# A change to a kernel

A Trainium2 kernel in Tile. Each change is traced through the code before it is run; then its result is given, and at the end why.

## The inputs

From the reference program:

~~~python
D_MODEL = 1024
BATCH = 1
SEQ = 1024
DEPTH = 1
DEC_BATCH = 8
DEC_SEQ = 8
PAST_LEN = 8192
PAGE_SIZE = 128
SSD_EXPAND = 2
SSD_WIDTH = SSD_EXPAND * D_MODEL
SSD_HEAD_DIM = 64
SSD_HEADS = SSD_WIDTH // SSD_HEAD_DIM
SSD_GROUPS = 8
SSD_HEADS_PER_GROUP = SSD_HEADS // SSD_GROUPS
SSD_STATE = 128
SSD_CONV = 4
SSD_CHUNK = 128
SSD_CONV_DIM = SSD_WIDTH + 2 * SSD_GROUPS * SSD_STATE
S5_WIDTH = D_MODEL
S5_GROUP_SIZE = 16
S5_GROUPS = S5_WIDTH // S5_GROUP_SIZE
S5_STATE = 64
DT_MIN = 0.001
DT_MAX = 0.1
NORM_EPS = 1e-6
PROJ_SIZES = (SSD_WIDTH, SSD_CONV_DIM, SSD_HEADS, S5_WIDTH, S5_WIDTH, D_MODEL, D_MODEL)
PROJ_DIM = sum(PROJ_SIZES)
kernel_name = 'hybrid_ssd_s5_gated_decode_step'
_first_inputs = setup_inputs
_narrow_inputs = setup_inputs
~~~

The reference program's inputs, by name, type and shape:

~~~text
x_prompt: float32 [1, 1024, 1024]
x_sample: float32 [8, 8, 1024]
state_conv: float32 [1, 8, 3, 4096]
state_ssm: float32 [1, 8, 32, 64, 128]
state_s5_re: float32 [1, 8, 64, 64]
state_s5_im: float32 [1, 8, 64, 64]
norm_w: float32 [1, 1024]
w_in: float32 [1, 1024, 10272]
conv_w: float32 [1, 4, 4096]
conv_b: float32 [1, 4096]
dt_bias: float32 [1, 32]
A_log: float32 [1, 32]
D_ssd: float32 [1, 32]
ssd_norm_w: float32 [1, 2048]
w_down_ssd: float32 [1, 2048, 1024]
lam_re: float32 [1, 64, 64]
lam_im: float32 [1, 64, 64]
log_dt: float32 [1, 64]
B_re: float32 [1, 64, 64, 16]
B_im: float32 [1, 64, 64, 16]
C_re: float32 [1, 64, 16, 64]
C_im: float32 [1, 64, 16, 64]
D_s5: float32 [1, 1024]
w_glu: float32 [1, 1024, 1024]
b_glu: float32 [1, 1024]
w_down_s5: float32 [1, 1024, 1024]
w_out: float32 [1, 1024, 1024]
final_norm_w: float32 [1024]
~~~

## The kernel

This version passes the check below. Parts that the changes do not touch are left out, as marked.

~~~python
import math
from contextlib import ExitStack
import numpy as np
import concourse.bacc as bacc
import concourse.bass as bass
import concourse.tile as tile
from concourse import mybir
from concourse.bass_utils import run_bass_kernel_spmd
F32 = mybir.dt.float32
F32R = mybir.dt.float32r
I32 = mybir.dt.int32
AF = mybir.ActivationFunctionType
ALU = mybir.AluOpType
MUL, ADD, SUB, MAX, MIN = ALU.mult, ALU.add, ALU.subtract, ALU.max, ALU.min
P = 128
TOK = 1088
BLOCKS = ((0, 512), (512, 288), (800, 288))
HALF, QTR = 544, 272
RAW = 4
RATE_S5, RATE_SSD = 1.45, 1.5
WARM = 8
EPS = 1e-6
NOSYNC = mybir.DependencyInfo(mybir.DependencyClass.NoSync, mybir.DependencyReason.DATA)
NEG = -1e30
W_GLU, W_DS5, W_DSSD, W_OUT = 80, 88, 96, 112
C_ID, C_TRI, C_NEG, C_STRI, C_SNEG, C_SBLK, C_SB8, C_EYE, C_ONE, C_R4 = 0, 128, 256, 384, 448, 512, 576, 584, 600, 728
NCONST = 732
K_NW, K_CW, K_CB, K_SNW, K_BG, K_DS, K_D5, K_DTB, K_AL, K_FW = 0, 8, 136, 168, 184, 192, 208, 216, 248, 280
NPACK = 288
class Ordered:
    def __init__(self, tc, engine):
        self.tc, self.engine, self.last = tc, engine, None
    def __getattr__(self, name):
        f = getattr(self.engine, name)
        def call(*args, **kw):
            ins = f(*args, **kw).ins
            if self.last is not None:
                self.tc.add_manual_dep(ins, self.last.name, NOSYNC, reason="order")
            self.last = ins
        return call
class Kernel:
    def __init__(self, ctx, tc, a):
        self.ctx, self.tc, self.a, self.nc = ctx, tc, a, tc.nc
        self.n = 0
        self.pe = Ordered(tc, tc.nc.tensor)
        self.sync0 = Ordered(tc, tc.nc.sync)
        self.side = []
        self.credit = 0.0
    def pool(self, name, side=None, **kw):
        p = self.tc.tile_pool(name=name, bufs=1, side=side, reuse_waits="tile", **kw)
        return p
    def name(self, s):
        self.n += 1
        return f"{s}_{self.n}"
    def t(self, pool, shape, tag, bufs=1, dt=F32):
        return pool.tile(shape, dt, tag=tag, bufs=bufs, name=self.name(tag))
    def mm(self, *args, **kw):
        self.pe.matmul(*args, **kw)
    def tr(self, *args):
        self.pe.transpose(*args)
    def psum(self, tag):
        bufs = {"d": 3, "t": 2, "y": 2, "s": 1}[tag]
        return self.pp.tile([P, 512], F32, tag=tag, bufs=bufs, name=self.name("ps" + tag))
    def rsqrt_steps(self, pool, v, shape, tag, V):
        y = self.t(pool, shape, tag + "y")
        w = self.t(pool, shape, tag + "w")
        V.tensor_scalar(y.bitcast(I32), v.bitcast(I32), 1, None, op0=ALU.logical_shift_right)
        yield y
# ... lines 69 to 72 left out
        for _ in range(3):
# ... lines 74 to 78 left out
            yield y
    def rsqrt(self, pool, v, shape, tag, V=None):
        for y in self.rsqrt_steps(pool, v, shape, tag, V or self.nc.vector):
            pass
        return y
    def weights(self, idx, sync=None, S=None, V=None, width=P):
        nc = self.nc
        raw = self.t(self.wp, [P, 8, width], "raw", 2)
        hi = self.t(self.wp, [P, 8, width], "whi", 2, F32R)
        lo = self.t(self.wp, [P, 8, width], "wlo", 2, F32R)
        (sync or nc.sync).dma_start(raw, self.a["wt"][idx] if idx is not None else self.a["wdt"])
        if S is None:
            self.split((hi, lo, raw), nc.scalar, nc.vector)
        return hi, lo, raw
    @staticmethod
    def split(w, S, V):
        hi, lo, raw = w
        S.copy(hi, raw)
        V.tensor_tensor(lo, raw, hi.bitcast(F32), op=SUB)
    def dense(self, idx, xh, xl, evac, width=P, blocks=BLOCKS, w=None):
        wh, wl, _ = w or self.weights(idx, width=width)
        n = 8
        for bi, (b0, nb) in enumerate(blocks):
            ps = self.psum("d")
            for k in range(n):
                for j, (l, m) in enumerate(((wh, xh), (wl, xh), (wh, xl))):
                    self.mm(ps[:width, :nb], l[:, k % 8], m[k][:, b0:b0 + nb],
                            start=k == 0 and j == 0, stop=k == n - 1 and j == 2)
            evac(bi, b0, nb, ps[:width, :nb])
            yield
    def drive(self, main, rate=0.0):
        for _ in main:
            self.credit += rate
            while self.credit >= 1:
                self.credit -= 1
                self.stage()
    def stage(self):
        while self.side:
            try:
                next(self.side[0])
                return True
            except StopIteration:
                self.side.pop(0)
        return False
    def flush(self):
        while self.stage():
            pass
        self.credit = 0.0
    def cmul(self, E, tmp, shape, ore, oim, ar, ai, br, bi, tag="cm"):
        for o, x, y, op in ((ore, br, bi, SUB), (oim, bi, br, ADD)):
            t1 = self.t(tmp, shape, tag + "1")
            t2 = self.t(tmp, shape, tag + "2")
            E.tensor_tensor(t1, ar, x, op=MUL)
            E.tensor_tensor(t2, ai, y, op=MUL)
            E.tensor_tensor(o, t1, t2, op=op)
    def setup(self):
        nc, ctx = self.nc, self.ctx
        self.cp = ctx.enter_context(self.pool("const", side="left"))
        self.wp = ctx.enter_context(self.pool("weights", side="left"))
        self.sg = ctx.enter_context(self.pool("stage", side="left"))
        self.pp = ctx.enter_context(self.pool("psum", space=bass.MemoryType.PSUM))
        self.dp = ctx.enter_context(self.tc.tile_pool(name="dram", bufs=1, space=bass.MemoryType.DRAM))
        self.cn = self.t(self.cp, [P, NCONST], "cn")
        self.pk = self.t(self.cp, [P, NPACK], "pk")
        cn = self.cn
        self.ident = cn[:, C_ID:C_ID + P]
        self.tri = cn[:, C_TRI:C_TRI + P]
        self.neg = cn[:, C_NEG:C_NEG + P]
        self.ones = cn[:, C_ONE:C_ONE + P]
        self.d = {}
        for nm, sh in (("cs", [32, TOK]), ("yz", [16, P, TOK]), ("ssq", [8, TOK]), ("rs", [8, TOK]),
                       ("sz5", [8, P, TOK]), ("ta", [8, P, TOK]), ("tb", [8, P, TOK]), ("mb", [8, P, TOK])):
            self.d[nm] = [self.dp.tile(sh[1:], F32, tag=f"{nm}{i}", name=f"d_{nm}{i}") for i in range(sh[0])] \
                if len(sh) == 3 else self.dp.tile(sh, F32, tag=nm, name=f"d_{nm}")
    def zt(self):
        return self.t(self.sg, [P, 512], "zt", 3)
    def norm_in(self, tiles, dst):
        nc, a, pk = self.nc, self.a, self.pk
        V, S, G = Ordered(self.tc, nc.vector), Ordered(self.tc, nc.scalar), Ordered(self.tc, nc.gpsimd)
        sync = self.sync0
        self.hh = [self.t(self.hp, [P, TOK], f"hh{k}", dt=F32R) for k in range(8)]
        self.hl = [self.t(self.hp, [P, TOK], f"hl{k}", dt=F32R) for k in range(8)]
        ws, bank, raw = {}, {}, {}
        W = HALF // 4
        nw = lambda k: pk[:, K_NW + k:K_NW + k + 1]
        sl = lambda h: slice(HALF * h, HALF * h + HALF)
        part = lambda h, b: slice(HALF * h + QTR * b, HALF * h + QTR * b + QTR)
        def weight(j, cuts=(0, 8)):
            ws[j] = [self.t(self.wp, [P, 8, P], tag, 2, dt) for tag, dt in (("whi", F32R), ("wlo", F32R), ("raw", F32))]
            for k in zip(cuts, cuts[1:]):
                sync.dma_start(ws[j][2][:, slice(*k)], a["wt"][tiles[j]][:, slice(*k)])
                yield
        def weight_split(j, k0, k1):
            wh, wl, wr = (x[:, k0:k1] for x in ws[j])
            S.copy(wh, wr)
            V.tensor_tensor(wl, wr, wh.bitcast(F32), op=SUB)
        def product(j, h, k):
            wh, wl, _ = ws[j]
            for b in range(2):
                if k == 0:
                    bank[j, h, b] = self.psum("tdyddtyd"[4 * h + 2 * (j % 2) + b])
                for i, (l, m) in enumerate(((wh, self.hh), (wl, self.hh), (wh, self.hl))):
                    self.mm(bank[j, h, b][:, :QTR], l[:, k], m[k][:, part(h, b)], start=k + i == 0, stop=k == 7 and i == 2)
        def pair(j, h, lag):
            for k in range(8 + lag):
                if k < 8:
                    product(j, h, k)
                if k >= lag:
                    product(j + 1, h, k - lag)
                for jj, kk in ((j, k), (j + 1, k - lag)):
                    if kk == 7:
                        for b in range(2):
                            ps = bank[jj, h, b][:, :QTR]
                            if jj < RAW:
                                raw[jj, h, b] = self.t(p0, [P, QTR], "z", 12)
                                S.copy(raw[jj, h, b], ps)
                            else:
                                self.silu_evac(dst[jj], HALF * h + QTR * b, ps)
                yield
        def some(g, n):
            for _ in range(n):
                next(g, None)
        with ExitStack() as st:
            p0 = st.enter_context(self.pool("p0", side="left"))
            wu = self.t(p0, [P, P], "wu")
            G.memset(wu, 0.0)
            on = self.t(p0, [P, 32], "on")
            G.memset(on, 1.0)
            acc = [self.psum("s"), None]
            for _ in range(WARM):
                self.mm(acc[0][:, :P], wu, wu, start=True, stop=True)
            xr, sq, half = {}, {}, {}
            rsb = self.t(p0, [P, TOK], "rsb")
            def load(h, k):
                xr[h, k] = self.t(p0, [P, HALF], "x", 16)
                sync.dma_start(xr[h, k], a["xt"][:, k, sl(h)])
            def split_hi(k, h):
                S.activation(self.hh[k][:, sl(h)], xr[h, k], AF.Copy, scale=nw(k))
            def split_lo(k, h):
                V.scalar_tensor_tensor(self.hl[k][:, sl(h)], xr[h, k], nw(k), self.hh[k][:, sl(h)].bitcast(F32), op0=MUL, op1=SUB)
            def square(k, h, E):
                t = sq[h, k] = self.t(p0, [P, HALF], "sq", 6)
                if E is S:
                    S.activation(t, xr[h, k], AF.Square)
                else:
                    E.tensor_tensor(t, xr[h, k], xr[h, k], op=MUL)
            def add(k, h):
                if k == 0 and h:
                    acc[h] = self.psum("s")
                for j in range(4):
                    self.mm(acc[h][32 * j:32 * j + 32, :W], on, sq[h, k][:, W * j:W * j + W], start=k == 0, stop=k == 7)
            def norms(h):
                v = self.t(p0, [P, W], "v", 2)
                V.tensor_scalar(v, acc[h][:, :W], 1.0 / 1024, EPS, op0=MUL, op1=ADD)
                rs = self.rsqrt(p0, v, [P, W], "r", V)
                half[h] = self.t(p0, [P, 4, W], "ex", 2)
                V.tensor_tensor(half[h], rs.unsqueeze(1).to_broadcast([P, 4, W]),
                                self.cn[:, C_R4:C_R4 + 4].unsqueeze(2).to_broadcast([P, 4, W]), op=MUL)
            def spread(h, b):
                ps = self.psum("s")
                self.mm(ps[:, :QTR], self.ones, half[h][:, 2 * b:2 * b + 2].rearrange("p j w -> p (j w)"), start=True, stop=True)
                S.copy(rsb[:, part(h, b)], ps[:, :QTR])
            def gates(h, js):
                for j in js:
                    for b in range(2):
                        z, th = raw[j, h, b], self.t(p0, [P, QTR], "th", 2)
                        G.tensor_tensor(z, z, rsb[:, part(h, b)], op=MUL)
                        S.activation(th, z, AF.Tanh, scale=0.5)
                        V.scalar_tensor_tensor(z, th, 1.0, z, op0=ADD, op1=MUL)
                        sync.dma_start(dst[j][:, part(h, b)], z)
            def finish(h):
                def scale(k):
                    (G if k % 2 else V).tensor_tensor(xr[h, k], xr[h, k], rsb[:, sl(h)], op=MUL)
                scale(0)
                scale(1)
                for k in range(8):
                    if k < 6:
                        scale(k + 2)
                    split_hi(k, h)
                    split_lo(k, h)
                    yield
            w0 = weight(0, (0, 2, 8))
            sync.dma_start(pk[:, :8], a["pk"][:, :8])
            next(w0)
            load(0, 0)
            next(w0)
            load(0, 1)
            some(weight(1), 1)
            for k in range(2, 8):
                load(0, k)
            sync.dma_start(self.cn, a["cn"])
            sync.dma_start(pk[:, 8:], a["pk"][:, 8:])
            for k in range(8):
                load(1, k)
            weight_split(0, 0, 2)
            split_hi(0, 0)
            split_lo(0, 0)
            weight_split(0, 2, 8)
            split_hi(1, 0)
            split_lo(1, 0)
            weight_split(1, 0, 8)
            for k in range(2, 8):
                split_hi(k, 0)
                split_lo(k, 0)
            for k in range(8):
                square(k, 0, S if k in (3, 5, 7) else G)
            for k in range(8):
                split_hi(k, 1)
                split_lo(k, 1)
            for k in range(6):
                square(k, 1, G)
            A = pair(0, 0, 2)
            some(A, 4)
            for k in range(8):
                some(A, 1)
                if k > 1:
                    add(k - 2, 0)
            some(A, 9)
            add(6, 0)
            add(7, 0)
            norms(0)
            some(weight(2), 1)
            some(weight(3), 1)
            A = pair(0, 1, 2)
            for k in range(10):
                some(A, 1)
                if k in (4, 5):
                    spread(0, k - 4)
                if k >= 6:
                    add(2 * k - 12, 1)
                    add(2 * k - 11, 1)
                if k == 6:
                    square(6, 1, S)
                    square(7, 1, S)
            some(A, 9)
            norms(1)
            weight_split(2, 0, 8)
            A = pair(2, 0, 4)
            gates(0, (0, 1))
            some(A, 1)
            weight_split(3, 0, 8)
            for k in range(1, 12):
                some(A, 1)
                if k in (5, 6):
                    spread(1, k - 5)
            some(A, 9)
            gates(1, (0, 1))
            gates(0, (2, 3))
            fA = finish(0)
            A = pair(2, 1, 4)
            for k in range(12):
                some(A, 1)
                some(fA, 1)
            some(A, 9)
            some(weight(4), 1)
            some(weight(5), 1)
            weight_split(4, 0, 8)
            gates(1, (2, 3))
            weight_split(5, 0, 8)
            for _ in finish(1):
                pass
        yield
        for h in range(2):
            yield from pair(4, h, 4)
    def decays(self, p):
        nc, pk, cn = self.nc, self.pk, self.cn
        V, S = nc.vector, nc.scalar
        cp = self.cp
        W = 288
        keep = lambda nm, w=W: self.t(cp, [P, w], nm)
        self.dt, self.ncs, self.dec = keep("dt"), keep("ncs"), keep("dec")
        self.etot, self.etots = keep("etot", 256), keep("etots", 256)
        if True:
            dts = self.t(p, [32, 1115], "xc", 8)
            b1, b2 = (self.t(p, [P, TOK], "ysb", 2) for _ in range(2))
            yield from self.dense(None, self.hh, self.hl,
                                  lambda bi, b0, nb, ps: S.copy(dts[:, b0:b0 + nb], ps), width=32)
            yield
            ps = self.psum("t")
            for c in range(9):
                n = P if c < 8 else 64
                self.tr(ps[:n, c * 32:(c + 1) * 32], dts[:, c * P:c * P + n], self.ident[:32, :32])
            dt = self.dt
# ... lines 362 to 364 left out
            s2, q, da = (b2[:, W * j:W * j + W] for j in range(3))
            nc.gpsimd.memset(v[64:, 256:], 0.0)
            V.tensor_tensor(v3(v)[:, :8], v3(ps[:, :W])[:, :8], bc(K_DTB)[:, :8], op=ADD)
            V.tensor_tensor(v[:64, 256:], ps[:64, 256:W], pk[:64, K_DTB:K_DTB + 32], op=ADD)
# ... lines 369 to 419 left out
    def conv_tile(self, p, idx, mt, out):
        nc = self.nc
        V, S, G = nc.vector, nc.scalar, nc.gpsimd
# ... lines 423 to 426 left out
        def evac(bi, b0, nb, ps):
            if bi < 2:
                S.copy(xp[:, 3 + b0:3 + b0 + nb], ps)
            else:
# ... lines 431 to 436 left out
                W = 1112
# ... lines 438 to 441 left out
                V.scalar_tensor_tensor(xc[:, :W], xp[:, :W], 1.0, xc[:, :W], op0=ADD, op1=MUL)
                out.append(xc)
        yield from self.dense(idx, self.hh, self.hl, evac)
    def gate_tile(self, p, idx, out):
        nc = self.nc
        sz = self.t(p, [P, TOK], "sz", 3)
        out.append(sz)
        def evac(bi, b0, nb, ps):
            th = self.zt()
            nc.scalar.activation(th[:, :nb], ps, AF.Tanh, scale=0.5)
            nc.vector.scalar_tensor_tensor(sz[:, b0:b0 + nb], th[:, :nb], 1.0, ps, op0=ADD, op1=MUL)
        yield from self.dense(idx, self.hh, self.hl, evac)
    def silu_evac(self, dst, b0, ps, sync=None):
        nc, nb = self.nc, ps.shape[1]
        th = self.zt()
        nc.scalar.activation(th[:, :nb], ps, AF.Tanh, scale=0.5)
        nc.vector.scalar_tensor_tensor(th[:, :nb], th[:, :nb], 1.0, ps, op0=ADD, op1=MUL)
        (sync or nc.sync).dma_start(dst[:, b0:b0 + nb], th[:, :nb])
    def silu_out(self, idx, dst):
        yield from self.dense(idx, self.hh, self.hl, lambda bi, b0, nb, ps: self.silu_evac(dst, b0, ps))
    def tanh_out(self, idx, dst):
        nc = self.nc
        def evac(bi, b0, nb, ps):
            th = self.zt()
            nc.scalar.activation(th[:, :nb], ps, AF.Tanh, scale=0.5)
            nc.sync.dma_start(dst[:, b0:b0 + nb], th[:, :nb])
        yield from self.dense(idx, self.hh, self.hl, evac)
    def ssd(self, p, g, xcs, szs):
        nc, a = self.nc, self.a
        V, S, G = nc.vector, nc.scalar, nc.gpsimd
# ... lines 472 to 478 left out
        def prepare(c):
            smp = c == 8
            L = 64 if smp else P
# ... lines 482 to 485 left out
            if smp:
                xs = []
                for src in (x0, x1, Bc, Cc):
                    d = self.t(p, [P, 64], "xsm", 4)
                    G.tensor_copy(d.rearrange("p (b t) -> p b t", t=8),
                                  src[:, 1027:].rearrange("p (b t) -> p b t", t=11)[:, :, :8])
                    xs.append(d)
            else:
                xs = [s[:, cl] for s in (x0, x1, Bc, Cc)]
            pt = self.psum("t")
# ... lines 496 to 498 left out
            m = self.t(p, [P, 4, L], "msk", 2)
            ng = self.cn[:64, C_SNEG:C_SNEG + 64] if smp else self.neg
            V.tensor_tensor(m[:L], ea[:L], ng.unsqueeze(1).to_broadcast([L, 4, L]), op=ADD)
            for h in range(4):
# ... lines 503 to 519 left out
        def outputs(c):
            L, hc, cl, xs, ea, m, bt, xdt, xd, bx = chunk[c]
            smp = c == 8
            if not smp:
# ... lines 524 to 526 left out
                if c == 0:
                    V.tensor_copy(new, sp[:, :256])
                else:
                    V.tensor_tensor(h4(new), h4(state[0]), self.etot[:, hc:hc + 4].unsqueeze(2).to_broadcast([P, 4, 64]), op=MUL)
                    V.tensor_tensor(new, new, sp[:, :256], op=ADD)
# ... lines 532 to 553 left out
        def round_(r):
            L, hc, cl, xs, ea, m, bt, xdt, xd, bx = chunk[8]
            for tag, b in (("s", 4 * r), ("t", 4 * r + 2)):
                sp = self.psum(tag)
                for j in range(2):
                    self.mm(sp[:, 256 * j:256 * j + 256], bx[:, b + j], xd[:64], start=True, stop=True)
                sv = s0[:, b:b + 2].rearrange("p b q -> p (b q)")
                V.tensor_tensor(sv, sv, sp, op=ADD)
        prepare(0)
        yield
        for c in range(9):
            if c < 8:
                prepare(c + 1)
                yield
            outputs(c)
            yield
        for q in range(2):
            V.scalar_tensor_tensor(ys[q], ys[q], 0.5, szs[q], op0=MUL, op1=MUL)
            nc.sync.dma_start(self.d["yz"][2 * g + q], ys[q])
            S.activation(szs[q], ys[q], AF.Square)
        for r in range(2):
            round_(r)
            yield
        nc.sync.dma_start(a["ssm_s"][g], s0)
        ps = self.psum("s")
        for j in range(4):
            for q in range(2):
                self.mm(ps[32 * j:32 * j + 32, :272], self.ones[:, :32], szs[q][:, 272 * j:272 * j + 272], start=q == 0, stop=q == 1)
        r = self.zt()[:, :272]
        S.copy(r, ps[:, :272])
        for j in range(4):
            nc.sync.dma_start(self.d["ssq"][g:g + 1, 272 * j:272 * j + 272], r[32 * j:32 * j + 1])
        yield
    def s5_params(self, p, px):
        nc, a = self.nc, self.a
        V, S, G = nc.vector, nc.scalar, nc.gpsimd
        prm = self.t(p, [P, 3, 32], "prm")
        self.sync0.dma_start(prm, a["s5p"])
        bp = self.t(px, [P, 2, 32, 16], "bp")
        self.sync0.dma_start(bp, a["s5b"])
        self.cp5 = self.t(p, [P, 2, 32, 16], "cp5")
        self.sync0.dma_start(self.cp5, a["s5c"])
        self.st0 = self.t(p, [P, 2, 32, 8], "st0")
        self.sync0.dma_start(self.st0, a["s5s"])
        tm = lambda nm, w=64: self.t(px, [P, w], nm)
        def exp(x, w, nm, want_m1):
            n, e, q = tm(nm + "n", w), tm(nm + "e", w), tm(nm + "q", w)
            V.tensor_scalar(x, x, -87.0, 88.0, op0=MAX, op1=MIN)
            big = 12582912.0 + 127.0
            V.tensor_scalar(n, x, 1.4426950408889634, big, op0=MUL, op1=ADD)
            V.tensor_scalar(e.bitcast(I32), n.bitcast(I32), 23, None, op0=ALU.logical_shift_left)
            V.tensor_scalar(n, n, big, None, op0=SUB)
            V.scalar_tensor_tensor(x, n, -0.693359375, x, op0=MUL, op1=ADD)
            V.scalar_tensor_tensor(x, n, 2.12194440e-4, x, op0=MUL, op1=ADD)
            V.tensor_scalar(q, x, 1.0 / 40320, None, op0=MUL)
            for c in (5040, 720, 120, 24, 6, 2):
                V.scalar_tensor_tensor(q, q, 1.0 / c, x, op0=ADD, op1=MUL)
            V.scalar_tensor_tensor(q, q, 1.0, x, op0=ADD, op1=MUL)
            V.tensor_tensor(q, q, e, op=MUL)
            m1 = None
            if want_m1:
                m1 = tm(nm + "m", w)
# ... lines 616 to 635 left out
        def reduce(x):
            n = tm("rn", 32)
            V.tensor_scalar(n, x, 1.0 / two_pi, 12582912.0, op0=MUL, op1=ADD)
            V.tensor_scalar(n, n, 12582912.0, None, op0=SUB)
            for c in (c1, c2, c3):
                V.scalar_tensor_tensor(x, n, -c, x, op0=MUL, op1=ADD)
# ... lines 642 to 646 left out
        V.tensor_scalar(h, ang, 0.5, None, op0=MUL)
        V.tensor_tensor(h2, h, h, op=MUL)
# ... lines 649 to 651 left out
        V.scalar_tensor_tensor(sn, sn, 1.0, h, op0=ADD, op1=MUL)
# ... lines 653 to 657 left out
        V.scalar_tensor_tensor(sin, cs, 1.0, sn, op0=ADD, op1=MUL)
        V.tensor_scalar(sin, sin, 2.0, None, op0=MUL)
        V.scalar_tensor_tensor(cm1, sn, -2.0, sn, op0=MUL, op1=MUL)
        V.tensor_scalar(cos, cm1, 1.0, None, op0=ADD)
        yield
        a_re, a_im = tm("a_re"), tm("a_im")
        V.tensor_tensor(a_re, mag, cos, op=MUL)
        V.tensor_tensor(a_im, mag, sin, op=MUL)
# ... lines 666 to 669 left out
        V.tensor_tensor(den, lr, lr, op=MUL)
        V.tensor_tensor(t2, li, li, op=MUL)
        V.tensor_tensor(den, den, t2, op=ADD)
# ... lines 673 to 677 left out
        cf = tm("cf")
        self.cmul(V, px, [P, 32], cf[:, :32], cf[:, 32:], m_re, a_im[:, :32], il[:, :32], il[:, 32:])
        b3 = lambda x, n=16: x.unsqueeze(2).to_broadcast([P, 32, n])
        yield
        self.bb = self.t(p, [P, 2, 32, 16], "bb")
        self.cmul(V, px, [P, 32, 16], self.bb[:, 0], self.bb[:, 1], b3(cf[:, :32]), b3(cf[:, 32:]), bp[:, 0], bp[:, 1])
        yield
        ap = self.ap = self.t(p, [P, 2, 32, 9], "ap")
# ... lines 686 to 690 left out
        for lo, n in ((1, 1), (2, 2), (4, 3)):
            self.cmul(V, px, [P, 32, n], ap[:, 0, :, lo + 1:lo + 1 + n], ap[:, 1, :, lo + 1:lo + 1 + n],
                      ap[:, 0, :, 1:1 + n], ap[:, 1, :, 1:1 + n], b3(ap[:, 0, :, lo], n), b3(ap[:, 1, :, lo], n))
        yield
# ... lines 695 to 704 left out
        for n in (1, 2, 4, 8):
            self.cmul(V, px, [P, 32, n], e1[:, 0, :, n:2 * n], e1[:, 1, :, n:2 * n], e1[:, 0, :, :n], e1[:, 1, :, :n],
                      b3(e1[:, 0, :, n - 1], n), b3(e1[:, 1, :, n - 1], n))
        yield
# ... lines 709 to 711 left out
        for lo, hi, n, o in ((1, 1, 1, 2), (1, 2, 1, 3), (2, 2, 1, 4), (1, 4, 3, 5)):
            self.cmul(V, px, [P, 32, n], e16[:, 0, :, o:o + n], e16[:, 1, :, o:o + n], e16[:, 0, :, lo:lo + n], e16[:, 1, :, lo:lo + n],
                      b3(e16[:, 0, :, hi], n), b3(e16[:, 1, :, hi], n))
        self.fin = self.t(p, [P, 2, 32, 9], "fin")
    def u_tile(self, p, i):
        nc = self.nc
        S = nc.scalar
        ub = self.t(p, [P, 8, 136], "ub", 1)
        def evac(bi, b0, nb, ps):
            npr = min(nb, 1024 - b0)
            S.copy(ub[:, :, 8 + b0 // 8:8 + (b0 + npr) // 8], ps[:, :npr].rearrange("p (c j) -> p j c", j=8))
            if npr < nb:
                S.copy(ub[:, :, 0:8], ps[:, npr:].rearrange("p (c j) -> p j c", j=8))
                nc.sync.dma_start(self.ud[i].rearrange("(j k) g c -> (k g) j c", j=8), ub)
        yield from self.dense(48 + i, self.hh, self.hl, evac)
    def s5(self, p):
        nc, a = self.nc, self.a
        V, S, G = nc.vector, nc.scalar, nc.gpsimd
        B = [dict() for _ in range(9)]
        def kernels(i):
# ... lines 732 to 734 left out
            gd = self.dp.tile([P, 240], F32, tag=f"gd{i}", name=f"d_gd{i}")
# ... lines 736 to 738 left out
            CA = self.t(p, [P, 2, 4, 9, 16], "CA", 2)
# ... lines 740 to 776 left out
        def inputs(i):
            b = B[i]
            ps4 = slice(4 * i, 4 * i + 4)
            U = b["U"] = self.t(p, [P, 8, 136], "U")
# ... lines 781 to 840 left out
        def run(g, n):
            for _ in range(n):
                next(g)
                yield
        ker = [kernels(i) for i in range(8)]
        next(ker[0])
        yield
        yield from run(ker[0], 1)
        for i in range(8):
            inp = inputs(i)
            next(inp)
            if i < 7:
                next(ker[i + 1])
            for _ in ker[i]:
                pass
# ... lines 856 to 865 left out
    def gelu_tile(self, p, i):
        nc = self.nc
        V, S = nc.vector, nc.scalar
        yl = self.t(p, [P, 8, 136], "yl", 2)
        nc.sync.dma_start(yl, self.yd[i].rearrange("(i k) g c -> (k g) i c", i=8))
        yg = self.t(p, [P, TOK], "yg", 1)
        S.activation(yg[:, :1024].rearrange("p (c j) -> p j c", j=8), yl[:, :, 8:], AF.Gelu_apprx_tanh)
        S.activation(yg[:, 1024:].rearrange("p (c j) -> p j c", j=8), yl[:, :, :8], AF.Gelu_apprx_tanh)
        S.copy(self.yh[i], yg)
        V.tensor_tensor(self.yl[i], yg, self.yh[i].bitcast(F32), op=SUB)
    def glu(self, p, gh, gl):
        nc, pk = self.nc, self.pk
        V, S, G = nc.vector, nc.scalar, nc.gpsimd
        bh = self.t(p, [P, 8], "bh")
        V.tensor_scalar(bh, pk[:, K_BG:K_BG + 8], 0.5, None, op0=MUL)
        for m in range(8):
            sz = self.t(p, [P, TOK], "sz", 2)
            nc.sync.dma_start(sz, self.d["sz5"][m])
            y = self.t(p, [P, TOK], "y", 1)
            G.tensor_tensor(y, self.yh[m].bitcast(F32), self.yl[m].bitcast(F32), op=ADD)
            G.tensor_tensor(sz, sz, y, op=MUL)
            def evac(bi, b0, nb, ps):
                sl = slice(b0, b0 + nb)
                t = self.zt()[:, :nb]
                S.activation(t, ps, AF.Tanh, scale=0.5, bias=bh[:, m:m + 1])
                V.scalar_tensor_tensor(t, t, 1.0, sz[:, sl], op0=ADD, op1=MUL)
                S.activation(gh[m][:, sl], t, AF.Copy, scale=0.25)
                V.scalar_tensor_tensor(gl[m][:, sl], t, 0.25, gh[m][:, sl].bitcast(F32), op0=MUL, op1=SUB)
            yield from self.dense(W_GLU + m, self.yh, self.yl, evac)
    def down_s5(self, gh, gl):
        nc = self.nc
        for m in range(8):
            def evac(bi, b0, nb, ps):
                sl = slice(b0, b0 + nb)
                tb = self.zt()[:, :nb]
                nc.sync.dma_start(tb, self.d["tb"][m][:, sl])
                nc.vector.scalar_tensor_tensor(tb, tb, 1.0, ps, op0=ADD, op1=MUL)
                nc.sync.dma_start(self.d["mb"][m][:, sl], tb)
            yield from self.dense(W_DS5 + m, gh, gl, evac)
    def group_norms(self, p):
        nc = self.nc
        V = nc.vector
        v = self.t(p, [P, 68], "gv")
        flat = lambda d: d.rearrange("g t -> (g t)").rearrange("(p c) -> p c", c=68)
        nc.sync.dma_start(v, flat(self.d["ssq"]))
        V.tensor_scalar(v, v, 1.0 / 256, EPS, op0=MUL, op1=ADD)
        r = self.rsqrt(p, v, [P, 68], "gn")
        nc.sync.dma_start(flat(self.d["rs"]), r)
    def yn_block(self, p, t0, hs, ls):
        nc = self.nc
        V, S = nc.vector, nc.scalar
        for k in range(16):
            if k % 2 == 0:
                rb = self.t(p, [P, HALF], "rb", 2)
                nc.sync.dma_start(rb, self.d["rs"][k // 2:k // 2 + 1, t0:t0 + HALF].partition_broadcast(P).rearrange("p o t -> p (o t)"))
            yz = self.t(p, [P, HALF], "yz", 3)
            nc.sync.dma_start(yz, self.d["yz"][k][:, t0:t0 + HALF])
            V.scalar_tensor_tensor(yz, yz, self.pk[:, K_SNW + k:K_SNW + k + 1], rb, op0=MUL, op1=MUL)
            h, l = self.t(p, [P, HALF], "ynh", 16, F32R), self.t(p, [P, HALF], "ynl", 16, F32R)
            S.copy(h, yz)
            V.tensor_tensor(l, yz, h.bitcast(F32), op=SUB)
            hs.append(h)
            ls.append(l)
            yield
    def down_ssd(self, p, t0, yn, mh, ml):
        nc = self.nc
        V, S = nc.vector, nc.scalar
        for m in range(8):
            ta, mb = self.t(p, [P, HALF], "ta", 2), self.t(p, [P, HALF], "mb", 2)
            nc.sync.dma_start(ta, self.d["ta"][m][:, t0:t0 + HALF])
            nc.sync.dma_start(mb, self.d["mb"][m][:, t0:t0 + HALF])
            ps = [self.psum("d") for _ in range(2)]
            for half in range(2):
                wh, wl, _ = self.weights(W_DSSD + 2 * m + half)
                for q in range(2):
                    qs = slice(QTR * q, QTR * q + QTR)
                    for k in range(8):
                        yh, yl = (c[8 * half + k][:, qs] for c in yn)
                        for j, (l, r) in enumerate(((wh, yh), (wl, yh), (wh, yl))):
                            self.mm(ps[q][:, :QTR], l[:, k], r, start=half + k + j == 0, stop=half == 1 and k == 7 and j == 2)
                    if half == 1:
                        V.scalar_tensor_tensor(ta[:, qs], ta[:, qs], 1.0, ps[q][:, :QTR], op0=ADD, op1=MUL)
                        V.tensor_tensor(ta[:, qs], ta[:, qs], mb[:, qs], op=ADD)
                        S.activation(mh[m][:, qs], ta[:, qs], AF.Copy, scale=0.5)
                        V.scalar_tensor_tensor(ml[m][:, qs], ta[:, qs], 0.5, mh[m][:, qs].bitcast(F32), op0=MUL, op1=SUB)
                    yield
    def out_proj(self, p, t0, mh, ml, last):
        nc, a = self.nc, self.a
        V, S, G = nc.vector, nc.scalar, nc.gpsimd
        xo = [self.t(p, [P, 8, QTR], "xo", 2) for _ in range(2)]
        for q in range(2):
            nc.sync.dma_start(xo[q], a["xt"][:, :, t0 + QTR * q:t0 + QTR * q + QTR])
        acc = [None, None]
        W = QTR // 4
        todo = []
        def add(q, m, sq):
            if m == 0:
                acc[q] = self.psum("y")
            for j in range(4):
                self.mm(acc[q][32 * j:32 * j + 32, :W], self.ones[:, :32], sq[:, W * j:W * j + W], start=m == 0, stop=m == 7)
        def finish(q):
            v = self.t(p, [P, W], "fv", 2)
            V.tensor_scalar(v, acc[q][:, :W], 1.0 / 1024, EPS, op0=MUL, op1=ADD)
            rs = self.rsqrt(p, v, [P, W], "fr")
            ex = self.t(p, [P, 4, W], "fx")
            V.tensor_tensor(ex, rs.unsqueeze(1).to_broadcast([P, 4, W]),
                            self.cn[:, C_R4:C_R4 + 4].unsqueeze(2).to_broadcast([P, 4, W]), op=MUL)
            yield
            rp = self.psum("t")
            self.mm(rp[:, :QTR], self.ones, ex.rearrange("p j w -> p (j w)"), start=True, stop=True)
            rc = self.zt()
            S.copy(rc[:, :QTR], rp[:, :QTR])
            for i in (5, 0, 1, 2, 6, 3, 4, 7):
                fw, o = self.pk[:, K_FW + i:K_FW + i + 1], xo[q][:, i]
                if i < 5:
                    V.scalar_tensor_tensor(o, o, fw, rp[:, :QTR], op0=MUL, op1=MUL)
                else:
                    G.tensor_scalar(o, o, fw, 1.0, op0=MUL, op1=MUL)
                    G.tensor_tensor(o, o, rc[:, :QTR], op=MUL)
                nc.sync.dma_start(a["y"][:, i, t0 + QTR * q:t0 + QTR * q + QTR], o)
        ws = {}
        order = [(m, q) for m in range(8) for q in range(2)]
        if last:
            order[12:] = [(6, 0), (7, 0), (6, 1), (7, 1)]
        for m, q in order:
            if m not in ws:
                ws[m] = self.weights(W_OUT + m)
            def evac(_, b0, nb, ps):
                o = xo[q][:, m]
                V.tensor_tensor(o, o, ps, op=ADD)
                sq = self.zt()
                S.activation(sq[:, :nb], o, AF.Square)
                if todo:
                    add(*todo.pop())
                todo.append((q, m, sq))
            yield from self.dense(None, mh, ml, evac, blocks=((QTR * q, QTR),), w=ws[m])
            if last and (m, q) == (6, 1):
                first = finish(0)
                next(first)
        if last:
            for _ in first:
                pass
        def end():
            add(*todo.pop())
            for q in (1,) if last else (0, 1):
                f = finish(q)
                next(f)
                yield
                for _ in f:
                    pass
        self.ending = end()
    def build(self):
        nc, a = self.nc, self.a
        self.setup()
        right, left = ExitStack(), ExitStack()
        self.hp = right.enter_context(self.pool("hT", side="right"))
        self.ud = [self.dp.tile([P, 8, 136], F32, tag=f"ud{i}", name=f"d_ud{i}") for i in range(8)]
        self.yd = [self.dp.tile([P, 8, 136], F32, tag=f"yd{i}", name=f"d_yd{i}") for i in range(8)]
        p = left.enter_context(self.pool("s5", side="left"))
        start = self.norm_in([56 + m for m in range(6)], self.d["sz5"])
        next(start)
        with ExitStack() as sx:
            self.side = [self.s5_params(p, sx.enter_context(self.pool("s5x", side="left")))]
            self.drive(start, 0.5)
            for m in range(6, 8):
                self.drive(self.silu_out(56 + m, self.d["sz5"][m]), 1.0)
            self.flush()
        py = left.enter_context(self.pool("s5y", side="left"))
        for i in range(8):
            if i == 1:
                self.side = [self.s5(py)]
            self.drive(self.u_tile(py, i), RATE_S5)
        for m in range(8):
            self.drive(self.tanh_out(64 + m, self.d["ta"][m]), RATE_S5)
        self.flush()
        left.close()
        self.cst = self.t(self.cp, [P, 32, 8, 3], "cst")
        nc.sync.dma_start(self.cst, a["cst"])
        self.cwh = self.t(self.cp, [P, 160], "cwh")
        nc.vector.tensor_scalar(self.cwh, self.pk[:, K_CW:K_CW + 160], 0.5, None, op0=MUL)
        p = left.enter_context(self.pool("ssd", side="left"))
        self.cso = self.t(p, [P, 32, 9, 3], "cso")
        dec = self.decays(p)
        for _ in range(3):
            next(dec)
        self.side = [dec]
        for g in range(8):
            xcs, szs = [], []
            for j in range(4):
# ... lines 1055 to 1057 left out
            self.flush()
            self.side = [self.ssd(p, g, xcs, szs)]
        nc.sync.dma_start(a["conv"], self.cso)
        for m in range(5):
            self.drive(self.tanh_out(72 + m, self.d["tb"][m]), RATE_SSD)
        self.flush()
        left.close()
        p = left.enter_context(self.pool("y5", side="left"))
        self.yh = [self.t(p, [P, TOK], f"yh{k}", dt=F32R) for k in range(8)]
        self.yl = [self.t(p, [P, TOK], f"yl{k}", dt=F32R) for k in range(8)]
        with ExitStack() as st:
            p = st.enter_context(self.pool("y5x", side="left"))
            for k in range(8):
                self.gelu_tile(p, k)
            for m in range(5, 8):
                self.drive(self.tanh_out(72 + m, self.d["tb"][m]))
        right.close()
        pg = right.enter_context(self.pool("y5g", side="right"))
        gh = [self.t(pg, [P, TOK], f"gh{k}", dt=F32R) for k in range(8)]
        gl = [self.t(pg, [P, TOK], f"gl{k}", dt=F32R) for k in range(8)]
        with ExitStack() as st:
            self.drive(self.glu(st.enter_context(self.pool("glu", side="left")), gh, gl))
        left.close()
        p = left.enter_context(self.pool("yn", side="left"))
        self.group_norms(p)
        yn = [], []
        self.side = [self.yn_block(p, 0, *yn)]
        self.drive(self.down_s5(gh, gl), 0.75)
        self.flush()
        right.close()
        pr = right.enter_context(self.pool("out", side="right"))
        for b in range(2):
            mh = [self.t(pr, [P, HALF], f"mh{k}", dt=F32R) for k in range(8)]
            ml = [self.t(pr, [P, HALF], f"ml{k}", dt=F32R) for k in range(8)]
            self.drive(self.down_ssd(pr, HALF * b, yn, mh, ml), 0.34)
            self.flush()
            if b == 0:
                yn = [], []
                self.side = [self.yn_block(p, HALF, *yn)]
            self.drive(self.out_proj(pr, HALF * b, mh, ml, b == 1), 1.1 * (b == 0))
            self.flush()
            self.side = [self.ending]
        self.flush()
        right.close()
        left.close()
def _consts():
    c = np.zeros((P, NCONST), np.float32)
# ... lines 1105 to 1110 left out
    same = j[:, None] // 8 == j[None, :] // 8
# ... lines 1112 to 1120 left out
_PERM = (np.arange(8)[:, None, None] * 128 + np.arange(8)[None, None, :] * 16 + np.arange(16)[None, :, None]).reshape(-1)
def _tiles(w):
    K, M = w.shape
    return w.reshape(K // P, P, M // P, P).transpose(2, 1, 0, 3)
def _pairs(v):
    r = v.reshape((32, 2) + v.shape[1:])
    return np.ascontiguousarray(r.transpose((1, 2, 0) + tuple(range(3, r.ndim))).reshape((P, 32) + v.shape[2:]))
def host_in(x_prompt, x_sample, state_conv, state_ssm, state_s5_re, state_s5_im, norm_w, w_in,
# ... lines 1129 to 1133 left out
    for g in range(8):
        for c0 in (2048 + 256 * g, 2048 + 256 * g + 128, 4096 + 128 * g, 5120 + 128 * g, 256 * g, 256 * g + 128):
            cols.append(np.arange(c0, c0 + 128))
    cols += [6176 + _PERM, 7200 + _PERM, np.arange(8224, 10272)]
    wi = _tiles(w[:, np.concatenate(cols)])
# ... lines 1139 to 1166 left out
_OUTS = {"y": (P, 8, TOK), "conv": (P, 32, 9, 3), "ssm_p": (8, P, 256), "ssm_s": (8, P, 8, 256), "s5o": (P, 2, 32, 9)}
def host_out(r):
    y = np.asarray(r["y"]).transpose(2, 1, 0).reshape(TOK, 1024)
    cv = np.asarray(r["conv"]).transpose(2, 3, 1, 0).reshape(9, 3, 4096)
    sp = np.asarray(r["ssm_p"]).transpose(0, 2, 1).reshape(1, 1, 32, 64, P)
    ss = np.asarray(r["ssm_s"]).transpose(2, 0, 3, 1).reshape(1, 8, 32, 64, P)
    s5 = np.asarray(r["s5o"]).reshape(2, 64, 2, 32, 9).transpose(2, 4, 3, 0, 1).reshape(2, 9, 64, 64)
    c = np.ascontiguousarray
    return (c(y[:1024].reshape(1, 1024, 1024)), c(y[1024:].reshape(8, 8, 1024)), c(cv[:1][None]), c(sp),
            c(s5[0, 8:][None]), c(s5[1, 8:][None]), c(cv[1:][None]), c(ss), c(s5[0, :8][None]), c(s5[1, :8][None]))
def build(tc, nc, a, **kw):
    with ExitStack() as ctx:
        Kernel(ctx, tc, a).build(**kw)
def kernel(**inputs):
    arrays = {k: np.ascontiguousarray(v) for k, v in host_in(**inputs).items()}
    nc = bacc.Bacc("TRN2", target_bir_lowering=False, num_devices=1)
    a = {k: nc.dram_tensor(k, v.shape, mybir.dt.from_np(v.dtype), kind="ExternalInput").ap() for k, v in arrays.items()}
    for k, s in _OUTS.items():
        a[k] = nc.dram_tensor(k, s, F32, kind="ExternalOutput").ap()
    with tile.TileContext(nc) as tc:
        build(tc, nc, a)
    r = run_bass_kernel_spmd(nc, [arrays], core_ids=[0])
    return host_out(r.results[0])
~~~

## The check

Each version is built for the chip and then run in the instruction-level simulator with its race detector on. The run must end, and the outputs must be finite and agree with the reference within bounds. A version can fail by a data race, a semaphore race, a deadlock, NaN or inf, wrong values, a read of memory that it has not written, or a refusal by the build. The simulator fills memory that was never written with NaN and refuses most reads of bytes that still belong to an earlier tile. Tile gives a tile its slot at its first write; tiles of one tag take their slots in the order in which the code first writes them, while other ready work may be reordered; a deadlock over slots is found when the kernel is built. The race detector takes semaphore waits and drains, with what follows from them, as order. Queue order serves between TensorE's matmuls and transposes, except in the row-tile case below; on another engine it does not order a compute instruction's write after an earlier compute instruction's read, whatever the distance. It also counts as data races, when nothing orders them, two engines on one PSUM bank and 32-partition quadrant, reads included; two matmuls from different row tiles of one tiling mode into one bank and quadrant; and two Pool instructions in which different Q7 cores both read or both write the same 16 partitions, the cores being counted from each operand's start partition. A wait on an engine's compute instruction covers its earlier compute instructions. Most reads of SBUF or PSUM bytes last written under another tensor's name are refused, padding included.

## Change 1, to the kernel above

~~~diff
--- before.py
+++ after.py
@@ -16,7 +16,7 @@
 TOK = 1088
 BLOCKS = ((0, 512), (512, 288), (800, 288))
 HALF, QTR = 544, 272
-RAW = 4
+RAW, SQ = 4, 5
 RATE_S5, RATE_SSD = 1.45, 1.5
 WARM = 8
 EPS = 1e-6
@@ -152,9 +152,9 @@
                 if len(sh) == 3 else self.dp.tile(sh, F32, tag=nm, name=f"d_{nm}")
     def zt(self):
         return self.t(self.sg, [P, 512], "zt", 3)
-    def norm_in(self, tiles, dst):
+    def norm_in(self, tiles, dst, V, params):
         nc, a, pk = self.nc, self.a, self.pk
-        V, S, G = Ordered(self.tc, nc.vector), Ordered(self.tc, nc.scalar), Ordered(self.tc, nc.gpsimd)
+        S, G = Ordered(self.tc, nc.scalar), Ordered(self.tc, nc.gpsimd)
         sync = self.sync0
         self.hh = [self.t(self.hp, [P, TOK], f"hh{k}", dt=F32R) for k in range(8)]
         self.hl = [self.t(self.hp, [P, TOK], f"hl{k}", dt=F32R) for k in range(8)]
@@ -190,7 +190,7 @@
                         for b in range(2):
                             ps = bank[jj, h, b][:, :QTR]
                             if jj < RAW:
-                                raw[jj, h, b] = self.t(p0, [P, QTR], "z", 12)
+                                raw[jj, h, b] = self.t(p0, [P, QTR], "z", 8)
                                 S.copy(raw[jj, h, b], ps)
                             else:
                                 self.silu_evac(dst[jj], HALF * h + QTR * b, ps)
@@ -217,7 +217,7 @@
             def split_lo(k, h):
                 V.scalar_tensor_tensor(self.hl[k][:, sl(h)], xr[h, k], nw(k), self.hh[k][:, sl(h)].bitcast(F32), op0=MUL, op1=SUB)
             def square(k, h, E):
-                t = sq[h, k] = self.t(p0, [P, HALF], "sq", 6)
+                t = sq[h, k] = self.t(p0, [P, HALF], "sq", SQ)
                 if E is S:
                     S.activation(t, xr[h, k], AF.Square)
                 else:
@@ -228,10 +228,10 @@
                 for j in range(4):
                     self.mm(acc[h][32 * j:32 * j + 32, :W], on, sq[h, k][:, W * j:W * j + W], start=k == 0, stop=k == 7)
             def norms(h):
-                v = self.t(p0, [P, W], "v", 2)
+                v = self.t(p0, [P, W], "v")
                 V.tensor_scalar(v, acc[h][:, :W], 1.0 / 1024, EPS, op0=MUL, op1=ADD)
                 rs = self.rsqrt(p0, v, [P, W], "r", V)
-                half[h] = self.t(p0, [P, 4, W], "ex", 2)
+                half[h] = self.t(p0, [P, 4, W], "sq", SQ)
                 V.tensor_tensor(half[h], rs.unsqueeze(1).to_broadcast([P, 4, W]),
                                 self.cn[:, C_R4:C_R4 + 4].unsqueeze(2).to_broadcast([P, 4, W]), op=MUL)
             def spread(h, b):
@@ -239,13 +239,20 @@
                 self.mm(ps[:, :QTR], self.ones, half[h][:, 2 * b:2 * b + 2].rearrange("p j w -> p (j w)"), start=True, stop=True)
                 S.copy(rsb[:, part(h, b)], ps[:, :QTR])
             def gates(h, js):
+                todo = []
                 for j in js:
                     for b in range(2):
-                        z, th = raw[j, h, b], self.t(p0, [P, QTR], "th", 2)
+                        z, th = raw[j, h, b], self.zt()[:, :QTR]
                         G.tensor_tensor(z, z, rsb[:, part(h, b)], op=MUL)
                         S.activation(th, z, AF.Tanh, scale=0.5)
-                        V.scalar_tensor_tensor(z, th, 1.0, z, op0=ADD, op1=MUL)
-                        sync.dma_start(dst[j][:, part(h, b)], z)
+                        todo.append((z, th, dst[j][:, part(h, b)]))
+                        if len(todo) > 1:
+                            gate(*todo.pop(0))
+                gate(*todo.pop())
+            def gate(z, th, out):
+                G.tensor_tensor(th, th, z, op=MUL)
+                G.tensor_tensor(z, z, th, op=ADD)
+                sync.dma_start(out, z)
             def finish(h):
                 def scale(k):
                     (G if k % 2 else V).tensor_tensor(xr[h, k], xr[h, k], rsb[:, sl(h)], op=MUL)
@@ -285,38 +292,37 @@
             for k in range(8):
                 split_hi(k, 1)
                 split_lo(k, 1)
-            for k in range(6):
+            for k in range(4):
                 square(k, 1, G)
             A = pair(0, 0, 2)
-            some(A, 4)
+            some(A, 2)
             for k in range(8):
                 some(A, 1)
-                if k > 1:
-                    add(k - 2, 0)
+                add(k, 0)
             some(A, 9)
-            add(6, 0)
-            add(7, 0)
             norms(0)
+            some(params, 4)
             some(weight(2), 1)
             some(weight(3), 1)
             A = pair(0, 1, 2)
             for k in range(10):
                 some(A, 1)
-                if k in (4, 5):
-                    spread(0, k - 4)
-                if k >= 6:
-                    add(2 * k - 12, 1)
-                    add(2 * k - 11, 1)
-                if k == 6:
-                    square(6, 1, S)
-                    square(7, 1, S)
+                if k in (6, 7):
+                    spread(0, k - 6)
+                if k >= 8:
+                    for kk in range(4):
+                        add(4 * k - 32 + kk, 1)
+                if k == 7:
+                    for kk in range(4, 8):
+                        square(kk, 1, S if kk % 2 else G)
+                    weight_split(2, 0, 8)
             some(A, 9)
             norms(1)
-            weight_split(2, 0, 8)
             A = pair(2, 0, 4)
             gates(0, (0, 1))
             some(A, 1)
             weight_split(3, 0, 8)
+            some(params, 4)
             for k in range(1, 12):
                 some(A, 1)
                 if k in (5, 6):
@@ -326,13 +332,14 @@
             gates(0, (2, 3))
             fA = finish(0)
             A = pair(2, 1, 4)
+            some(weight(4), 1)
+            some(weight(5), 1)
             for k in range(12):
                 some(A, 1)
                 some(fA, 1)
+                if k == 8:
+                    weight_split(4, 0, 8)
             some(A, 9)
-            some(weight(4), 1)
-            some(weight(5), 1)
-            weight_split(4, 0, 8)
             gates(1, (2, 3))
             weight_split(5, 0, 8)
             for _ in finish(1):
@@ -584,9 +591,9 @@
         for j in range(4):
             nc.sync.dma_start(self.d["ssq"][g:g + 1, 272 * j:272 * j + 272], r[32 * j:32 * j + 1])
         yield
-    def s5_params(self, p, px):
+    def s5_params(self, p, px, V):
         nc, a = self.nc, self.a
-        V, S, G = nc.vector, nc.scalar, nc.gpsimd
+        G = nc.gpsimd
         prm = self.t(p, [P, 3, 32], "prm")
         self.sync0.dma_start(prm, a["s5p"])
         bp = self.t(px, [P, 2, 32, 16], "bp")
@@ -1022,10 +1029,12 @@
         self.ud = [self.dp.tile([P, 8, 136], F32, tag=f"ud{i}", name=f"d_ud{i}") for i in range(8)]
         self.yd = [self.dp.tile([P, 8, 136], F32, tag=f"yd{i}", name=f"d_yd{i}") for i in range(8)]
         p = left.enter_context(self.pool("s5", side="left"))
-        start = self.norm_in([56 + m for m in range(6)], self.d["sz5"])
-        next(start)
+        V = Ordered(self.tc, nc.vector)
         with ExitStack() as sx:
-            self.side = [self.s5_params(p, sx.enter_context(self.pool("s5x", side="left")))]
+            params = self.s5_params(p, sx.enter_context(self.pool("s5x", side="left")), V)
+            start = self.norm_in([56 + m for m in range(6)], self.d["sz5"], V, params)
+            next(start)
+            self.side = [params]
             self.drive(start, 0.5)
             for m in range(6, 8):
                 self.drive(self.silu_out(56 + m, self.d["sz5"][m]), 1.0)
~~~

### Trace

1. Hunks in order.
 - `SQ = 5`, a count for tag "sq".
 - `norm_in` receives `V` and `params`; V is no longer created inside.
 - Tag "z" goes from 12 to 8 slots.
 - "sq" goes from 6 to 5 slots.
 - "v" goes to 1 slot; `half[h]` moves from "ex" to "sq".
 - `gates` uses `zt()` for `th` and a one-deep `todo`; the new `gate` runs on Pool.
 - The schedule of squares, adds, spreads, `weight_split(2)` and `params` changes.
 - `weight(4)`, `weight(5)` and `weight_split(4)` move earlier.
 - `s5_params` takes V and loses S.
 - `build` opens s5x before p0 and shares one Ordered V.

2. Tag "sq", five slots. First writes are h0 squares #0 to #7, h1 squares 0 to 3 as #8 to #11, half[0] as #12, h1 squares 4 to 7 as #13 to #16, and half[1] as #17. First trip: #5 is `square(5, 0, S)` and needs #0 released by `add(0, 0)`. That add follows pair steps 0, 1 and 2, whose operands need splits 0 to 2 of half 0 and the splits of weights 0 and 1. All of those precede the squares on Activation and Vector. #6 needs `add(1, 0)` and #7 needs `add(2, 0)`; these need only squares 1 and 2 plus half-0 splits. #8 to #11 need adds 3 to 6, and `add(3, 0)` needs square 3 on Activation, which precedes square 5. No cycle here.

3. Middle trip: #12 is written on Vector after acc[0] is complete, hence after `add(7, 0)`. Slots then hold #8 to #11 and one free slot. #13, `square(4, 1, G)`, needs a slot that `spread(0, 1)` releases at k=7. #14 to #16 need `add(0, 1)` to `add(2, 1)`, traced at k=8 after the squares. Does PE wait for those squares first? At k=8 it runs `product(1, 1, 6)` and then adds 0 to 3, reading only #8 to #11. acc[1] needs the single "s" bank, released by the `S.copy` of spread(0, 1), which stands before square 5 in the Activation chain. Adds 4 to 7 come at k=9. The chain opens in time. #17 follows acc[1]'s end, so every square is free by then.

4. PSUM "s": warm matmuls/acc[0], spread(0,0), spread(0,1), acc[1], spread(1,0), spread(1,1). spread(0,0) waits for `norms(0)`'s read of acc[0], placed on V before `some(params, 4)`. Each following allocation waits on an earlier Activation copy or on `norms(1)`. The banks of `"tdyddtyd"` are unchanged. The fourth "d", bank[1,1,1], waits on the copy of bank[0,0,1], which was placed in the previous pair. Activation copies at step 9 of pair(0,1) follow square 7 and `weight_split(2)`, neither of which needs PE work beyond k=8.

5. Pair(0,0) loop: `some(A, 2)` plus eight trips make ten steps, the full 8 + 2. add(k, 0) runs for k = 0 to 7 with start at 0 and stop at 7. For half 1, `4 * k - 32 + kk` gives 0 to 3 at k=8 and 4 to 7 at k=9. Squares 0 to 3 are made before and 4 to 7 at k=7, so each index appears once.

6. Tag "z", eight slots. raw[0..1, 0..1, b] makes eight tiles. raw[2,0,b] is first copied at step 7 of pair(2,0), and `gates(0, (0, 1))` is traced before that pair's first step, releasing four. raw[3,0,b] takes the other two of those four at step 11. `gates(1, (0, 1))` and `gates(0, (2, 3))` then release eight before pair(2,1). All Pool and Activation work of the gates precedes the waiting copies, so this closes.

7. Gates: trip 1 scales z0, writes th0 and only queues. Trip 2 scales z1, writes th1, then gates z0. Trip 4 leaves one entry, and `gate(*todo.pop())` drains it. th3 needs a fourth "zt" of three; th0 is released by gate 0, which stands before z2's scaling. Values: `th*z`, then `z + th*z`, equal to the former (th+1)*z. Both operands lie in SBUF, legal for Pool, all start at partition 0, so each Q7 core keeps its own 16 partitions. Tile supplies waits for the data dependencies. `gate` is defined after `gates` but before any call, so the name is bound.

8. Weights: `weight_split(2)` at k=7 writes whi/wlo slots of ws[0]. The last reader is `product(0, 1, 7)`, emitted in the same k=7 step. The raw slot for weight(2) is free after `weight_split(0, 2, 8)`. `weight(4)` and `weight(5)` need raw slots read by splits 2 and 3, both earlier. `weight_split(4)` at k=8 of pair(2,1) needs `product(2, 1, 7)`, done at step 7. Does split 4 hold up `product(3, 1, ·)`? Those products read ws[3] and half 1, whose splits are earlier. No hold. `finish(0)` rewrites half 0 of hh/hl while pair(2,1) reads half 1.

9. Params on ordered V: the first segment issues its DMAs on `sync0` after all loads and before weight 2. Destinations are fresh s5 and s5x tiles, so nothing blocks the queue. Vector ops placed after `norms(0)` depend on those DMAs and on their own earlier results. The "cm1"/"cm2" single slots are freed by the preceding V op. More than eight yields, or fewer, is handled by `next(g, None)` and by `self.side = [params]`. S disappears: the printed parts of `s5_params` use only V, sync0 and cmul. The omitted lines cannot be decided.

10. Pool stack: s5, s5x, then p0 on the left; p0 closes at the first yield, s5x later. Last-in first-out holds. "v" with one slot is rewritten in `norms(1)`, later in the V chain than its first reads.

11. Space: s5x now coexists with p0. Const is about 13,296 B, weights 24,576, stage 6,144, hh/hl 69,632. p0 is 34,816 for x, 10,880 sq, 8,704 z, 4,352 rsb, and about 2,300 small. These make about 174,700 B. The printed s5 tiles prm, cp5, st0, bb, ap and fin add 15,232, giving roughly 189,900. s5x has bp 4,096, the cm pair 4,096 and small tiles; e1 and e16, whose declarations are omitted, come on top. An estimate near 210,000 lies under the roughly 212,992 B the Trainium skill's SBUF page gives as usable, but the exact total cannot be formed.

12. Weighing: no race, value error or cycle follows from the printed lines. The riskiest new access is the Activation write of `square(5, 1)` into a recycled "sq" slot, closed by `add(0, 1)` reading only #8 and preceding every wait on squares 4 to 7. The residual doubt is the SBUF total with s5x beneath p0, and an unseen S in `s5_params`. The forecast is that the version passes.

Verdict before the run: it passes the check (chance of passing: 77 in 100).

### Result

The version passed the check.

## Why change 1 passed

A near version deadlocked:

~~~text
DeadlockException: Deadlock detected!
Tile sq_58_288 (needed by I-289, InstTensorTensor from kernel.py::36) is waiting for a slot of tag 'sq' of pool 'p0' (bufs=5); all of that tag's slots are held by sq_53_278, sq_54_280, sq_55_282, sq_56_284, sq_57_286.
If the tiles on a line above must be live at the same time, raise bufs= for their tag or give some of them another tag.
  line 1195, in kernel: with tile.TileContext(nc) as tc:
~~~

From that version to this one:

~~~diff
--- before.py
+++ after.py
@@ -293,5 +293,5 @@
                 split_hi(k, 1)
                 split_lo(k, 1)
-            for k in range(6):
+            for k in range(4):
                 square(k, 1, G)
             A = pair(0, 0, 2)
@@ -314,6 +314,6 @@
                         add(4 * k - 32 + kk, 1)
                 if k == 7:
-                    square(6, 1, S)
-                    square(7, 1, S)
+                    for kk in range(4, 8):
+                        square(kk, 1, S if kk % 2 else G)
                     weight_split(2, 0, 8)
             some(A, 9)
~~~

The tightest place is tag "sq" with `SQ = 5` around `norms(0)`. Half-1 squares 0 to 3 hold four slots until `add(0, 1)` to `add(3, 1)`, traced at k=8. `half[0]` takes the fifth and `spread(0, 1)` frees it at k=7, before squares 4 to 7 are traced. Square 4 takes that slot; squares 5 to 7 take those freed by `add(0, 1)` to `add(2, 1)`, which need none of squares 4 to 7. `for k in range(4):` keeps this open.

The near version had `range(6)`. Its message shows five holders and a sixth tile, `sq_58_288`, waiting for a tensor-tensor instruction: likely half-1 squares 0 to 4 and `square(5, 1, G)`. A slot returns only with `add(0, 1)`. On the ordered PE that add follows both spreads, which read `half[0]`, and `half[0]` is first written after the sixth square. So the sixth square waits on itself.

The rule comes from the check's text: tiles of one tag are first written in code order, and a slot is taken at that write. In the kernel before the change, six slots held the six squares and `half[0]` had its own tag "ex".

On a chip. No chip run of this version is shown, and a pass in the simulator leaves that open.

The trace in hindsight. The forecast was right. Steps 2 and 3 decided it: they number the 18 "sq" tiles, place `half[0]` as #12, and show #13 taking the slot that `spread(0, 1)` frees and #14 to #16 those of `add(0, 1)` to `add(2, 1)`. The near version's deadlock lies on that same path. Step 9 leaves unprinted lines of `s5_params` open, and step 11's 210,000 B is an estimate over undeclared e1 and e16. The pass settles both for the build: the space fits and no missing `S` is met.

To carry over. When a tile moves into a tag whose slot count is cut, number that tag's first writes in code order and check that the instruction freeing each slot needs neither the tile that waits for that slot nor one first written after that tile in the tag. Follow the engine order that the kernel forces, here PE's spreads ahead of its adds.
